# A change to a kernel

A Trainium2 kernel in raw Bass. Each change is traced through the code before it is run; then its result is given, and at the end why.

## The inputs

From the reference program:

~~~python
D_MODEL = 1024
BATCH = 1
SEQ = 512
DEPTH = 2
CHUNK = 128
A_GROUPS = 4
A_GROUP_DIM = 128
A_WIDTH = A_GROUPS * A_GROUP_DIM
DIL_WINDOWS = (128, 512, 2048)
DIL_RATES = (1, 4, 16)
N_DIL = 3
B_HEADS = 8
B_HEAD_DIM = 64
B_WIDTH = B_HEADS * B_HEAD_DIM
ROPE_DIM = B_HEAD_DIM // 4
ROPE_THETA = 500000.0
C_WIDTH = 512
C_KERNEL = 31
D_WIDTH = 512
D_KERNEL = 3
D_FF = -(-8 * D_MODEL // (3 * 256)) * 256
EPS = 1e-6
NEG_INF = -1e30
AB_IN = 2 * A_WIDTH + 3 * N_DIL * B_HEADS * B_HEAD_DIM
AB_OUT = A_WIDTH + B_WIDTH
CD_IN = 2 * C_WIDTH + 3 * D_WIDTH
CD_OUT = C_WIDTH + D_WIDTH
N_AB = (DEPTH + 1) // 2
N_CD = DEPTH // 2
kernel_name = 'hybrid_gmlp_dilattn_conformer_shortconv'
_drawn_inputs = setup_inputs
def setup_inputs(seed: int = 0) -> dict:
    key = jax.random.key(seed)
    ks = jax.random.split(key, 24)
    f32 = jnp.float32
    def nrm(k, shape, scale):
        return jax.random.normal(k, shape, f32) * scale
    def gain(k, shape):
        return 1.0 + 0.05 * jax.random.normal(k, shape, f32)
    return {
        'x': jax.random.normal(ks[0], (BATCH, SEQ, D_MODEL), f32),
        'ab_norm_g': gain(ks[1], (N_AB, D_MODEL)),
        'ab_w_in': nrm(ks[2], (N_AB, D_MODEL, AB_IN), D_MODEL ** -0.5),
        'sgu_norm_g': gain(ks[3], (N_AB, A_WIDTH)),
        'sgu_norm_b': nrm(ks[4], (N_AB, A_WIDTH), 0.02),
        'sgu_w': nrm(ks[5], (N_AB, A_GROUPS, CHUNK, CHUNK), 0.5 * CHUNK ** -0.5),
        'sgu_bias': gain(ks[6], (N_AB, A_GROUPS, CHUNK)),
        'q_norm_g': gain(ks[7], (N_AB, N_DIL, B_HEAD_DIM)),
        'k_norm_g': gain(ks[8], (N_AB, N_DIL, B_HEAD_DIM)),
        'ab_w_out': nrm(ks[9], (N_AB, AB_OUT, D_MODEL), AB_OUT ** -0.5),
        'cd_norm_g': gain(ks[10], (N_CD, D_MODEL)),
        'cd_w_in': nrm(ks[11], (N_CD, D_MODEL, CD_IN), D_MODEL ** -0.5),
        'conv_c_w': nrm(ks[12], (N_CD, C_KERNEL, C_WIDTH), C_KERNEL ** -0.5),
        'conv_c_b': nrm(ks[13], (N_CD, C_WIDTH), 0.02),
        'c_ln_g': gain(ks[14], (N_CD, C_WIDTH)),
        'c_ln_b': nrm(ks[15], (N_CD, C_WIDTH), 0.02),
        'conv_d_w': nrm(ks[16], (N_CD, D_KERNEL, D_WIDTH), D_KERNEL ** -0.5),
        'cd_w_out': nrm(ks[17], (N_CD, CD_OUT, D_MODEL), CD_OUT ** -0.5),
        'ffn_norm_g': gain(ks[18], (DEPTH, D_MODEL)),
        'ffn_w_gate': nrm(ks[19], (DEPTH, D_MODEL, D_FF), D_MODEL ** -0.5),
        'ffn_w_up': nrm(ks[20], (DEPTH, D_MODEL, D_FF), D_MODEL ** -0.5),
        'ffn_w_down': nrm(ks[21], (DEPTH, D_FF, D_MODEL), D_FF ** -0.5),
    }
def setup_inputs(seed=0):
    import zlib
    import numpy as np
    out = dict(_drawn_inputs(seed))
    spreads = {}
    factors = {'sgu_norm_g': 5.646,
     'sgu_norm_b': 26.966,
     'q_norm_g': 8.0,
     'k_norm_g': 8.0,
     'conv_c_b': 4.637,
     'c_ln_g': 3.362,
     'c_ln_b': 8.0,
     'sgu_bias': 3.072}
    for name, (base, spread) in spreads.items():
        noise = np.random.default_rng([zlib.crc32(name.encode()), seed]).standard_normal(out[name].shape)
        drawn = base * np.exp(spread * noise) if base else spread * noise
        out[name] = __import__('jax').numpy.asarray(drawn.astype(out[name].dtype))
    for name, factor in factors.items():
        out[name] = (out[name] * factor).astype(out[name].dtype)
    return out
~~~

## The kernel

This version passes the check below. Parts that the changes do not touch are left out, as marked.

~~~python
from contextlib import ExitStack
import concourse.bass as bass
from concourse import mybir
F32 = mybir.dt.float32
F32R = mybir.dt.float32r
I32 = mybir.dt.int32
ALU = mybir.AluOpType
ACT = mybir.ActivationFunctionType
P = 128
T = 512
D = 1024
KD = D // P
FF = 2816
NF = FF // P
TB = T // P
HALF = NF // 2
PAIRS = 4
NB_SLOTS = 9
A_SLOTS = 8
AB_SLOTS = A_SLOTS + NB_SLOTS * PAIRS + NB_SLOTS
GU_SLOTS = 2 * NF
DN_SLOTS = 2 * KD
CD_SLOTS = 20
CDO_SLOTS = 8
C_TAPS = 31
D_TAPS = 3
KEYS = T + 2 * P
EPS = 1e-6
# ... lines 29 to 31 left out
S_FFN0 = AB_SLOTS
S_DN0 = S_FFN0 + GU_SLOTS
S_CD = S_DN0 + DN_SLOTS
S_FFN1 = S_CD + CD_SLOTS + CDO_SLOTS
S_DN1 = S_FFN1 + GU_SLOTS
V_QK = 0
V_AB, V_F0, V_CD, V_F1 = 6, 14, 22, 30
V_CW = 38
V_CB = V_CW + 4 * C_TAPS
V_LG = V_CB + 4
V_LB = V_LG + 4
V_DW = V_LB + 4
V_N = V_DW + 4 * D_TAPS
C_ID = 0
# ... lines 46 to 50 left out
MISC = 2
SC = 3
PT = 5
OB = 7
STAT, BC = 7, 6
def build(nc, x_cls, x_nat, w_ab, w_dn0, w_cd, w_dn1, vecs_d, consts_d, rows_d, sguw_d, masks_d, rope_d, out):
    with ExitStack() as ctx:
        def alloc(c, name, shape, dt=F32):
            return c.enter_context(nc.sbuf_tensor(name, shape, dt))
        def sem(name):
            return ctx.enter_context(nc.semaphore(name))
        xres = alloc(ctx, "xres", [P, KD, T])
        xg_hi = alloc(ctx, "xg_hi", [P, KD, T], F32R)
        xg_lo = alloc(ctx, "xg_lo", [P, KD, T], F32R)
# ... lines 65 to 67 left out
        sq_acc = alloc(ctx, "sq_acc", [P, T])
        sq_buf = alloc(ctx, "sq_buf", [P, 2, T])
        tmp = alloc(ctx, "tmp", [P, 2, T])
        vecs = alloc(ctx, "vecs", [P, V_N])
# ... lines 72 to 82 left out
        ident = consts[:, C_ID:C_ID + P]
        with ExitStack() as ab:
# ... lines 85 to 91 left out
            with ExitStack() as a:
                vg = alloc(a, "vg", [P, 4, T])
# ... lines 94 to 104 left out
        with ExitStack() as ffn:
            h_hi = alloc(ffn, "h_hi", [P, NF, T], F32R)
            h_lo = alloc(ffn, "h_lo", [P, NF, T], F32R)
            g_act = alloc(ffn, "g_act", [P, 2, T])
        with ExitStack() as cd:
            ccat_hi = alloc(cd, "ccat_hi", [P, KD, T], F32R)
            ccat_lo = alloc(cd, "ccat_lo", [P, KD, T], F32R)
            c_in = alloc(cd, "c_in", [P, 4, T])
            c_acc = alloc(cd, "c_acc", [P, 4, T])
            c_gate = alloc(cd, "c_gate", [P, 2, T])
            c_sig = alloc(cd, "c_sig", [P, 2, T])
# ... lines 116 to 126 stand in the diff
        dve = sem("dve")
        xh_ready, xg_ready, sq_ready, sq_used = sem("xh_ready"), sem("xg_ready"), sem("sq_ready"), sem("sq_used")
        stat_ready, rstd_tok, bc_ready, rstd_ready = (
            sem(n) for n in ("stat_ready", "rstd_tok", "bc_ready", "rstd_ready"))
        a_lin, gelu_done, sguw_masked, vt_ready, ln_ready, mix_ready, cat_f, cat_h, cat_l = (
            sem(n) for n in ("a_lin", "gelu_done", "sguw_masked", "vt_ready", "ln_ready", "mix_ready",
                             "cat_f", "cat_h", "cat_l"))
        qkv_used, qk_cur_ready = sem("qkv_used"), sem("qk_cur_ready")
        scores_ready, scores_used, exp_done, probs_ready, pt_ready, pt_out, pv_done = (
            sem(n) for n in ("scores_ready", "scores_used", "exp_done", "probs_ready", "pt_ready", "pt_out",
                             "pv_done"))
        misc_ready, misc_used, rq_ready = sem("misc_ready"), sem("misc_used"), sem("rq_ready")
        out_ready, out_used = sem("out_ready"), sem("out_used")
        up_used, lin_ready, silu_done, h_f, h_h, h_ready, dn_used = (
# ... lines 141 to 146 stand in the diff
            return raw[:, (s % 3) * KD * P:(s % 3 + 1) * KD * P]
        def raw_late(q, tiles):
            return raw[:, (q % 4) * HALF * P:((q % 4) * HALF + tiles) * P]
        def hi_lo_ab(s):
            o = (s % 3) * 16 * P
            return split[:, o:o + KD * P], split[:, o + KD * P:o + 2 * KD * P]
        def hi_lo_late(q, tiles):
            o = (q % 2) * 22 * P
            return split[:, o:o + tiles * P], split[:, o + tiles * P:o + 2 * tiles * P]
# ... lines 156 to 161 left out
        def _(sp):
            def load(dst, src, s_):
                sp.dma_start(dst, src).then_inc(s_, 16)
# ... lines 165 to 177 stand in the diff
            with sp.Fori(1, 6) as i:
                for b in range(3):
                    sp.wait_ge(lo_ready, 3 * i + (b - 2))
                    slot(w_ab, 3 * i + b, raw_ab(b), raw3[b])
            sp.wait_ge(xg_ready, KD)
            sp.wait_ge(sq_used, KD)
# ... lines 184 to 211 left out
        def _(pool):
# ... lines 213 to 215 left out
            def lo_part(s, src, hi_lo):
                hi, lo = hi_lo
                pool.wait_ge(hi_ready, s + 1)
                pool.tensor_tensor(lo, src, hi.bitcast(F32), ALU.subtract).then_inc(lo_ready, 1)
            with pool.Fori(0, 17) as i:
                for b in range(3):
# ... lines 222 to 254 stand in the diff
                if s >= 3:
                    act.wait_ge(slot_done, s - 2)
                act.activation(hi_lo_ab(s)[0], raw_ab(s), ACT.Copy).then_inc(hi_ready, 1)
                act.wait_ge(a_lin, j + 1)
                dst = vg[:, j, :] if j < 4 else u[:, j - 4, :]
                act.activation(natural(dst), classes(tmp[:, j % 2, :]), ACT.Gelu).then_inc(gelu_done, 1)
# ... lines 261 to 274 left out
            def pair_stage(st, attn, proj=True):
                for j in range(NB_SLOTS):
# ... lines 277 to 280 left out
                    if attn and j < 8:
                        attention_softmax(j, n)
                    if not (isinstance(st, int) and s + 2 >= AB_SLOTS):
                        act.wait_ge(raw3[(j + 1) % 3], 16 * (3 * st + (S_PAIR + j + 2) // 3 + 1))
# ... lines 285 to 291 stand in the diff
                        bank = MISC if j == 8 else j % 2
                        if j < 6:
                            if attn:
                                act.wait_ge(qk_cur_ready, 6 * st)
                            act.activation(qk_next[:, j, :], ps[:, bank, :], ACT.Copy)
                            if j >= 2:
                                act.wait_ge(misc_ready, misc_ssq(st, j // 2 - 1, attn))
# ... lines 299 to 303 left out
                        else:
                            if j == 6 and attn:
                                act.wait_ge(misc_ready, misc_base(st, attn) + 3)
                            act.activation(v_raw[:, j - 6, :], ps[:, bank, :], ACT.Copy).then_inc(qkv_used, 1)
                if attn:
                    concat_hi(st + 3, 4 + st, tmp[:, 0, :])
            pair_stage(0, False)
# ... lines 311 to 330 stand in the diff
                    for h in range(2):
                        f = 2 * i + (f0 + h)
                        act.wait_ge(lin_ready, f + 1)
                        act.activation(g_act[:, 0, :], tmp[:, 0, :], ACT.Silu).then_inc(silu_done, 1)
                        for e in range(2):
                            b = 2 * h + e + 3
                            tiles = next_tiles if last and b >= 4 else KD
                            hi_late(4 * i + (s0 + b), b % 4, tiles, 64 * 0 + 16 * (i + (q0 // 4 + b // 4 + 1)))
                            if e == 0:
                                act.wait_ge(h_f, f + 1)
                                dst = h_hi[:, f - f0, :] if isinstance(i, int) else \
                                    h_hi[:, bass.ds(2 * i + h, 1), :].rearrange("p a t -> p (a t)")
                                act.activation(dst, g_act[:, 1, :], ACT.Copy).then_inc(h_h, 1)
                n = GU_SLOTS // 4
# ... lines 345 to 368 stand in the diff
                    n_cat += 1
                if q == 21:
                    for i in range(4):
                        act.wait_ge(xc_ready, i + 1)
                        act.wait_ge(sq_used, 3 * KD + i - 1)
                        act.activation(sq_buf[:, i % 2, :], c_acc[:, i, :], ACT.Square).then_inc(sq_ready, 1)
                if q == 22:
                    for i in range(4):
                        act.wait_ge(cn_ready, i + 1)
                        act.activation(c_in[:, i, :], c_acc[:, i, :], ACT.Silu, scale=vecs[:, V_LG + i:V_LG + i + 1],
                                       bias=vecs[:, V_LB + i:V_LB + i + 1]).then_inc(csilu_done, 1)
# ... lines 380 to 394 stand in the diff
        def _(pe):
            def passes(out_, hi, lo, t, m_hi, m_lo, first, last):
                w_hi, w_lo = hi[:, t * P:(t + 1) * P], lo[:, t * P:(t + 1) * P]
                pe.matmul(out_, w_hi, m_hi, start=first, stop=False)
                pe.matmul(out_, w_hi, m_lo, start=False, stop=False)
                return pe.matmul(out_, w_lo, m_hi, start=False, stop=last)
            def project(s, hi_lo, bank, act_hi, act_lo, kts=range(KD), ready=None):
                pe.wait_ge(lo_ready, s + 1)
                for t, k in enumerate(kts):
                    if ready is not None:
                        pe.wait_ge(ready[0], ready[1] + k + 1)
                    last = passes(ps[:, bank, :], *hi_lo, t, act_hi[:, k, :], act_lo[:, k, :], t == 0,
                                  t == len(kts) - 1)
                last.then_inc(slot_done, 1)
            def norm_sums(which, mean_col):
                pe.wait_ge(sq_used, (8, 16, 24, 28, 36)[which - 1])
                for r in range(TB):
                    last = pe.matmul(ps[:, STAT, r:r + 1], sq_acc[:, r * P:(r + 1) * P],
                                     consts[:, mean_col:mean_col + 1], start=True, stop=True)
                last.then_inc(stat_ready, 1)
            def norm_spread(which):
                pe.wait_ge(rstd_tok, which)
                for r in range(TB):
                    last = pe.transpose(ps[:, BC, r * P:(r + 1) * P],
                                        rstd_t[:, r:r + 1].to_broadcast([P, P]), ident)
                last.then_inc(bc_ready, 1)
# ... lines 421 to 432 stand in the diff
                rows_ = slice(64 * h, 64 * h + 64)
                cls = slice(r * P, (r + 1) * P)
                if j:
# ... lines 436 to 440 left out
            def turn(n):
                pe.wait_ge(probs_ready, n + 1)
                for c in range(KEYS // P):
                    last = pe.transpose(probsT[:, c * P:(c + 1) * P], prob[:, c * P:(c + 1) * P], ident)
                last.then_inc(pt_ready, 1)
            def weigh(j, n):
# ... lines 447 to 449 left out
                for c, (g, blk) in enumerate(blocks):
                    last = pe.matmul(ps[64 * h:64 * h + 64, OB, r * P:(r + 1) * P],
# ... lines 452 to 472 left out
            def head_spread(b, t, k, st):
                misc_done_before(k)
                pe.wait_ge(rq_ready, 3 * st + b + 1)
                for r in range(TB):
                    c = (t * TB + r) * 2
                    last = pe.transpose(ps[:, MISC, r * P:(r + 1) * P],
                                        wide[:, c * 64:(c + 2) * 64], ident)
                last.then_inc(misc_ready, 1)
            def pair_stage(st, attn, proj=True):
                base = misc_base(st, attn)
                nv = 3 if attn else 0
                for j in range(NB_SLOTS):
# ... lines 485 to 495 left out
                    if attn and j == 1:
                        turn_v(2, st, base + 2)
                    if proj:
                        if j in (2, 4, 6):
                            head_sums(j // 2 - 1, base + nv + 3 * (j // 2 - 1), st)
# ... lines 501 to 513 stand in the diff
                            pe.wait_ge(qkv_used, 9 * st + j - 1)
# ... lines 515 to 521 stand in the diff
                            pe.wait_ge(qkv_used, 9 * st)
                        else:
# ... lines 524 to 535 stand in the diff
                            for c in range(TB):
                                last = pe.matmul(ps[:, SC + g, c * P:(c + 1) * P], vg[:, c, g * P:(g + 1) * P],
                                                 sguw[:, g, :], start=True, stop=True)
                            last.then_inc(mix_ready, 1)
                    if attn and j >= 1:
# ... lines 541 to 552 left out
            for n in range(KD):
                pe.wait_ge(out_used, max(KD, 6 + n))
                last = passes(ps[:, n % 3, :], hi, lo, n, cat_hi[:, KD - 1, :], cat_lo[:, KD - 1, :], True, True)
                last.then_inc(out_ready if n < KD - 1 else slot_done, 1)
            def gate_up(s0, q0, f0, which):
                def body(i, first):
                    for b in range(4):
                        if not first:
                            pe.wait_ge(up_used if b % 2 else lin_ready, 2 * i + (f0 + b // 2 - 1))
                        elif b == 0:
# ... lines 563 to 569 stand in the diff
                    body(i, False)
            xg_base = {2: KD, 3: 2 * KD, 4: 3 * KD}
            norm_index = {2: 2, 3: 3, 4: 5}
            def down(s1, f0, n0):
                def body(i, first):
                    for b in range(4):
                        bank = 4 + b // 2
# ... lines 577 to 588 stand in the diff
                body(0, True)
                with pe.Fori(1, DN_SLOTS // 4) as i:
                    body(i, False)
            gate_up(S_FFN0, 0, 0, 2)
            down(S_DN0, 0, 0)
            e = 0
            pe.wait_ge(dn_used, KD)
            for q in range(CD_SLOTS):
                if e >= 6:
# ... lines 598 to 604 stand in the diff
                q = CD_SLOTS + m
                hi, lo = hi_lo_late(q, KD)
                pe.wait_ge(lo_ready, S_CD + q + 1)
                for n in range(2):
                    pe.wait_ge(cd_used, e - 5)
                    for t in range(4):
                        last = passes(ps[:, e % 6, :], hi, lo, 4 * n + t, ccat_hi[:, 4 * half + t, :],
                                      ccat_lo[:, 4 * half + t, :], t == 0, t == 3)
                    if n == 0:
                        last.then_inc(cdo_ready, 1)
# ... lines 615 to 621 stand in the diff
                last.then_inc(mean_ready, 1)
            pe.wait_ge(ccat_l, 4)
            out_slot(0, 1)
# ... lines 625 to 636 left out
        def _(v):
            order = [0, 0]
            def link(ins, fence=True):
                order[1] += 1
                ins.then_inc(dve, 1)
                if fence:
                    v.wait_ge(dve, order[0] + order[1])
            def gate():
                link(v.memset(gate_cell[:], 0.0), fence=False)
            def rsqrt(n):
                m, y, t, h = (z[:, 0:n] for z in (st_m, st_y, st_t, st_h))
                link(v.tensor_scalar(t.bitcast(I32), m.bitcast(I32), 1, None, ALU.logical_shift_right), fence=False)
                link(v.tensor_scalar(h, m, -0.5, None, ALU.mult))
                link(v.tensor_scalar(y.bitcast(I32), t.bitcast(I32), -1.0, MAGIC, ALU.mult, ALU.add))
                for _ in range(3):
# ... lines 652 to 663 stand in the diff
                rsqrt(TB)
                v.tensor_copy(rstd_t[:], st_y[:, 0:TB]).then_inc(rstd_tok, 1)
                if spread:
                    v.wait_ge(bc_ready, which)
# ... lines 668 to 694 stand in the diff
                gate()
                v.tensor_tensor_reduce(out=sm[:], in0=scores, in1=masks[:, j % TB, :], scale=-0.125, scalar=BIG,
                                       op0=ALU.add, op1=ALU.min, accum_out=nmax[:, j % 2:j % 2 + 1])\
# ... lines 698 to 706 left out
            def head_factors(b, k):
# ... lines 708 to 710 left out
                for t in range(2):
                    ins = v.tensor_tensor(m4[:, t, :, :],
# ... lines 713 to 715 left out
                ins = v.tensor_scalar(st_m[:, 0:16], st_m[:, 0:16], EPS, None, ALU.add)
# ... lines 717 to 753 left out
            def pair_stage(st, attn, proj=True):
                base = misc_base(st, attn)
                nv = 3 if attn else 0
                for j in range(NB_SLOTS):
# ... lines 758 to 773 left out
                    if proj and j in (3, 5, 7):
                        rotate((j - 3) // 2)
                    if attn and j == 0:
                        v_out(1, base + 1)
# ... lines 778 to 784 stand in the diff
                        if j == 0:
                            v.wait_ge(xnat_loaded, 16)
                        v.tensor_tensor(xres[:, j, :], xres[:, j, :], ps[:, j % 2, :], ALU.add).then_inc(out_used, 1)
                if proj:
# ... lines 789 to 810 left out
            def gmlp_gate():
                for g in range(4):
# ... lines 813 to 816 left out
                    bias = rows[:, 2, g * P:(g + 1) * P].unsqueeze(1).to_broadcast([P, TB, P])
# ... lines 818 to 831 left out
            with v.Fori(1, PAIRS) as st:
                order[0], order[1] = (st - 1) * per + start, 0
                pair_stage(st, True)
                assert order[1] == per, order[1]
            order[0], order[1] = 0, start + 3 * per
            pair_stage(PAIRS, True, proj=False)
# ... lines 838 to 844 stand in the diff
                        f = 2 * i + (f0 + h)
                        v.wait_ge(slot_done, 4 * i + (s0 + 2 * h + 1))
                        scaled(tmp[:, 0, :], 2 * h).then_inc(lin_ready, 1)
                        v.wait_ge(slot_done, 4 * i + (s0 + 2 * h + 2))
                        scaled(tmp[:, 1, :], 2 * h + 1).then_inc(up_used, 1)
                        v.wait_ge(up_used, f + 1)
                        v.wait_ge(silu_done, f + 1)
                        v.tensor_tensor(g_act[:, 1, :], g_act[:, 0, :], tmp[:, 1, :], ALU.mult).then_inc(h_f, 1)
# ... lines 853 to 892 stand in the diff
                scaled(tmp[:, i % 2, :], (2 * i) % 6).then_inc(cd_used, 1)
                v.wait_ge(slot_done, S_CD + 2 * i + 2)
                if i >= 2:
# ... lines 896 to 902 stand in the diff
                v.wait_ge(slot_done, S_CD + b + 1)
                scaled(tmp[:, 0, :], b % 6).then_inc(cd_used, 1)
                conv_steps(CONV_STEP, 4)
                v.wait_ge(slot_done, S_CD + b + 2)
                scaled(tmp[:, 1, :], (b + 1) % 6).then_inc(cd_used, 1)
                v.wait_ge(cd_used, b + 2)
# ... lines 909 to 925 left out
            def add_out(m):
                nonlocal e
                for n in range(2):
                    if n == 0:
                        v.wait_ge(cdo_ready, m + 1)
                    else:
                        v.wait_ge(slot_done, S_CD + CD_SLOTS + m + 1)
# ... lines 933 to 945 stand in the diff
            v.wait_ge(bc_ready, 4)
            for i in range(4):
                v.tensor_tensor(c_acc[:, i, :], c_acc[:, i, :], ps[:, BC, :], ALU.mult).then_inc(cn_ready, 1)
            for i in range(4):
# ... lines 950 to 960 stand in the diff
CONV_EARLY = 10
CONV_STEP = 6
def misc_base(st, attn):
    return 9 + 12 * (st - 1) if attn else 0
# ... lines 965 to 969 left out
def kernel(**inputs):
# ... lines 971 to 977 left out
    def slot(w, c, ks=k8):
        return _tiles(w, [c] * len(ks), ks)
# ... lines 980 to 996 left out
    def down(layer):
        w = a["ffn_w_down"][layer]
        return np.stack([slot(w, 128 * n, list(range(HALF * h, HALF * h + HALF))) for n in range(8) for h in range(2)])
    w_ab = np.stack(slots + gate_up(0))
# ... lines 1001 to 1012 left out
    x_cls = np.ascontiguousarray(x.reshape(128, KD, 128, 4).transpose(0, 1, 3, 2).reshape(128, KD, T))
# ... lines 1014 to 1021 left out
    vecs = np.concatenate(qk + [cols(a["ab_norm_g"][0]), cols(a["ffn_norm_g"][0]), cols(a["cd_norm_g"][0]),
                                cols(a["ffn_norm_g"][1]), taps(a["conv_c_w"][0]), cols(a["conv_c_b"][0]),
                                cols(a["c_ln_g"][0]), cols(a["c_ln_b"][0]), taps(a["conv_d_w"][0])], axis=1)
# ... lines 1025 to 1056 left out
    for name in arrays:
        arrays[name] = np.ascontiguousarray(arrays[name])
        args.append(nc.dram_tensor(name, arrays[name].shape, _mybir.dt.float32, kind="ExternalInput").ap())
# ... lines 1060 to 1064 left out
~~~

## The check

Each version is built for the chip and then run in the instruction-level simulator with its race detector on. The run must end, and the outputs must be finite and agree with the reference within bounds. A version can fail by a data race, a semaphore race, a deadlock, NaN or inf, wrong values, a read of memory that it has not written, or a refusal by the build. The simulator fills memory that was never written with NaN and refuses most reads of bytes that still belong to an earlier tile.

## Change 1, to the kernel above

~~~diff
--- before.py
+++ after.py
@@ -116,11 +116,13 @@
             d_y = alloc(cd, "d_y", [P, 2, T])
             d_z = alloc(cd, "d_z", [P, 2, T])
             d_out = alloc(cd, "d_out", [P, 2, T])
+            prods = alloc(cd, "prods", [P, 3, T])
         ps = ctx.enter_context(nc.psum_tensor("ps", [P, 8, T], F32))
         scores = ps[:, SC:SC + 2, :].rearrange("p b t -> p (b t)")[:, 0:KEYS]
         probsT = ps[:, PT:PT + 2, :].rearrange("p b t -> p (b t)")[:, 0:KEYS]
-        x_loaded, xnat_loaded, const_loaded, a_loaded, rope_loaded, masks_loaded = (
-            sem(n) for n in ("x_loaded", "xnat_loaded", "const_loaded", "a_loaded", "rope_loaded", "masks_loaded"))
+        x_loaded = [sem(f"x_loaded_{k}") for k in range(KD)]
+        vecs_loaded, xnat_loaded, const_loaded, a_loaded, rope_loaded, masks_loaded = (
+            sem(n) for n in ("vecs_loaded", "xnat_loaded", "const_loaded", "a_loaded", "rope_loaded", "masks_loaded"))
         raw3 = [sem(f"raw3_{i}") for i in range(3)]
         raw4 = [sem(f"raw4_{i}") for i in range(4)]
         hi_ready, lo_ready, slot_done = sem("hi_ready"), sem("lo_ready"), sem("slot_done")
@@ -141,6 +143,7 @@
             sem(n) for n in ("up_used", "lin_ready", "silu_done", "h_f", "h_h", "h_ready", "dn_used"))
         cd_used, cgate_act, ccat_f, ccat_h, ccat_l, conv, mean_ready, xc_ready = (
             sem(n) for n in ("cd_used", "cgate_act", "ccat_f", "ccat_h", "ccat_l", "conv", "mean_ready", "xc_ready"))
+        c_ready, prod_ready, prod_added = sem("c_ready"), sem("prod_ready"), sem("prod_added")
         cn_ready, csilu_done, cdo_ready, stored = (
             sem(n) for n in ("cn_ready", "csilu_done", "cdo_ready", "stored"))
         def raw_ab(s):
@@ -165,13 +168,14 @@
             def slot(dram, index, dst, s_):
                 load(dst, dram[index, :, :] if isinstance(index, int) else
                      dram[bass.ds(index, 1), :, :].rearrange("a p n -> p (a n)"), s_)
-            load(vecs[:], vecs_d, const_loaded)
             slot(w_ab, 0, raw_ab(0), raw3[0])
+            load(vecs[:], vecs_d, vecs_loaded)
             for k in range(KD):
-                load(xres[:, k, :], x_cls[:, k, :], x_loaded)
+                load(xres[:, k, :], x_cls[:, k, :], x_loaded[k])
+                if k in (3, 7):
+                    s = k // 4 + 1
+                    slot(w_ab, s, raw_ab(s), raw3[s])
             load(consts[:], consts_d, const_loaded)
-            for s in (1, 2):
-                slot(w_ab, s, raw_ab(s), raw3[s])
             load(sguw[:], sguw_d, a_loaded)
             load(rows[:], rows_d, a_loaded)
             load(rope[:], rope_d, rope_loaded)
@@ -222,33 +226,51 @@
                     lo_part(3 * i + b, raw_ab(b), hi_lo_ab(b))
             for s in (51, 52):
                 lo_part(s, raw_ab(s), hi_lo_ab(s))
-            for start, n, tiles in ((S_FFN0, GU_SLOTS, KD), (S_DN0, DN_SLOTS, HALF),
-                                    (S_CD, CD_SLOTS + CDO_SLOTS + GU_SLOTS, KD), (S_DN1, DN_SLOTS, HALF)):
+            def lo_phase(start, n, tiles):
                 with pool.Fori(0, n // 4) as i:
                     for b in range(4):
                         lo_part(4 * i + (start + b), raw_late(b, tiles), hi_lo_late(b, tiles))
+            lo_phase(S_FFN0, GU_SLOTS, KD)
+            lo_phase(S_DN0, DN_SLOTS, HALF)
+            d = 1
+            for q in range(20):
+                lo_part(S_CD + q, raw_late(q, KD), hi_lo_late(q, KD))
+                for _ in range(2 if q >= 3 else 0):
+                    if d < C_TAPS:
+                        pool.wait_ge(prod_ready, d + 1)
+                        if d > 1:
+                            pool.wait_ge(prod_added, d - 1)
+                        pool.tensor_tensor(c_acc[:, 0, d:T], c_acc[:, 0, d:T], prods[:, d % 3, 0:T - d], ALU.add)\
+                            .then_inc(prod_added, 1)
+                        d += 1
+            assert d == C_TAPS
+            lo_phase(S_CD + 20, CDO_SLOTS + GU_SLOTS, KD)
+            lo_phase(S_DN1, DN_SLOTS, HALF)
         @block.scalar
         def _(act):
             def hi_late(s, q, tiles, fills):
                 act.wait_ge(raw4[q % 4], fills)
                 act.wait_ge(slot_done, s - 1)
                 act.activation(hi_lo_late(q, tiles)[0], raw_late(q, tiles), ACT.Copy).then_inc(hi_ready, 1)
-            def norm_tiles(which, col):
-                for k in range(KD):
-                    if which == 0:
-                        act.wait_ge(x_loaded, 16 * KD)
-                    act.activation(xg_hi[:, k, :], xres[:, k, :], ACT.Identity,
-                                   scale=vecs[:, col + k:col + k + 1]).then_inc(xh_ready, 1)
-                for k in range(KD):
-                    m = KD * which + k
-                    if m >= 2:
-                        act.wait_ge(sq_used, m - 1)
-                    act.activation(sq_buf[:, k % 2, :], xres[:, k, :], ACT.Square).then_inc(sq_ready, 1)
-            act.wait_ge(const_loaded, 32)
-            for s in range(2):
+            def x_hi(k, col):
+                gain = vecs[:, col + k:col + k + 1]
+                act.activation(xg_hi[:, k, :], xres[:, k, :], ACT.Identity, scale=gain).then_inc(xh_ready, 1)
+            def x_square(k, h, m):
+                if m >= 2:
+                    act.wait_ge(sq_used, m - 1)
+                act.activation(sq_buf[:, h, :], xres[:, k, :], ACT.Square).then_inc(sq_ready, 1)
+            def first_hi(s):
                 act.wait_ge(raw3[s], 16)
                 act.activation(hi_lo_ab(s)[0], raw_ab(s), ACT.Copy).then_inc(hi_ready, 1)
-            norm_tiles(0, V_AB)
+            first_hi(0)
+            act.wait_ge(vecs_loaded, 16)
+            for k in range(KD):
+                act.wait_ge(x_loaded[k], 16)
+                x_hi(k, V_AB)
+                if k == 4:
+                    first_hi(1)
+            for k in range(KD):
+                x_square(k, k % 2, k)
             for j in range(A_SLOTS):
                 s = j + 2
                 act.wait_ge(raw3[s % 3], 16 * (s // 3 + 1))
@@ -285,7 +307,7 @@
                         act.wait_ge(slot_done, s)
                         act.activation(hi_lo_ab(j + 1)[0], raw_ab(j + 1), ACT.Copy).then_inc(hi_ready, 1)
                     if proj:
-                        if not attn and j == 4:
+                        if not attn and j == 6:
                             for g in range(4):
                                 concat_hi(g, g + 1, tmp[:, g % 2, :])
                         act.wait_ge(slot_done, s + 1)
@@ -311,20 +333,13 @@
             with act.Fori(1, PAIRS) as st:
                 pair_stage(st, True)
             pair_stage(PAIRS, True, proj=False)
-            def ffn(layer, s0, which, col, q0, f0):
-                for q in range(2):
-                    hi_late(s0 + q, q, KD, 16 * ((q0 + q) // 4 + 1))
-                if which is not None:
-                    for k in range(KD):
-                        act.wait_ge(x_final[which], x_count[which] + k + 1)
-                        act.activation(xg_hi[:, k, :], xres[:, k, :], ACT.Identity,
-                                       scale=vecs[:, col + k:col + k + 1]).then_inc(xh_ready, 1)
-                    for k in range(KD):
-                        m = KD * which + k
-                        act.wait_ge(sq_used, m - 1)
-                        act.activation(sq_buf[:, k % 2, :], xres[:, k, :], ACT.Square).then_inc(sq_ready, 1)
-            x_final = {1: out_used, 2: dn_used, 3: cd_used}
-            x_count = {1: 8, 2: 0, 3: 28}
+            hi_late(S_FFN0, 0, KD, 16)
+            for k in range(KD):
+                act.wait_ge(out_used, KD + k + 1)
+                x_hi(k, V_F0)
+            hi_late(S_FFN0 + 1, 1, KD, 16)
+            for k in range(KD):
+                x_square(k, k % 2, KD + k)
             def gate_up(s0, q0, f0, next_tiles):
                 hi_late(s0 + 2, 2, KD, 16 * (q0 // 4 + 1))
                 def body(i, last):
@@ -345,24 +360,55 @@
                 with act.Fori(0, n - 1) as i:
                     body(i, False)
                 body(n - 1, True)
-            def down(s1, q1):
-                with act.Fori(0, DN_SLOTS // 4 - 1) as i:
+            def down(s1, q1, col=None, m0=0):
+                def body(i, last):
                     for b in range(3, 7):
-                        hi_late(4 * i + (s1 + b), b % 4, HALF, 16 * (i + (q1 // 4 + b // 4 + 1)))
-                hi_late(s1 + DN_SLOTS - 1, 3, HALF, 16 * (q1 // 4 + DN_SLOTS // 4))
-            ffn(0, S_FFN0, 1, V_F0, 0, 0)
+                        tiles = HALF if b == 3 or not last else KD
+                        if b == 3 or not last or col is not None:
+                            hi_late(4 * i + (s1 + b), b % 4, tiles, 16 * (i + (q1 // 4 + b // 4 + 1)))
+                        if col is not None and b in (3, 5):
+                            n = 2 * i + (b - 3) // 2
+                            act.wait_ge(dn_used, n + 1)
+                            x_hi(n, col)
+                            x_square(n, (b - 3) // 2, n + m0)
+                        if last and b == 5:
+                            break
+                for i in range(DN_SLOTS // 4):
+                    body(i, i == DN_SLOTS // 4 - 1)
             gate_up(S_FFN0, 0, 0, HALF)
-            down(S_DN0, GU_SLOTS)
+            down(S_DN0, GU_SLOTS, V_CD, 2 * KD)
             q_cd = GU_SLOTS + DN_SLOTS
-            ffn(1, S_CD, 2, V_CD, q_cd, 0)
-            n_sig = n_cat = 0
+            n_cat = 0
+            products = [0]
+            def pool_tap():
+                d = products[0]
+                if d == C_TAPS:
+                    return
+                w = V_CW + C_TAPS - 1 - d
+                if d == 0:
+                    act.wait_ge(c_ready, 1)
+                    act.activation(c_acc[:, 0, :], c_in[:, 0, :], ACT.Identity, scale=vecs[:, w:w + 1],
+                                   bias=vecs[:, V_CB:V_CB + 1]).then_inc(prod_ready, 1)
+                else:
+                    if d > 3:
+                        act.wait_ge(prod_added, d - 3)
+                    act.activation(prods[:, d % 3, :], c_in[:, 0, :], ACT.Identity, scale=vecs[:, w:w + 1])\
+                        .then_inc(prod_ready, 1)
+                products[0] += 1
             for q in range(CD_SLOTS + CDO_SLOTS):
                 if q < 8 and q % 2:
                     i = q // 2
                     act.wait_ge(cd_used, 2 * i + 2)
                     act.activation(c_sig[:, i % 2, :], c_gate[:, i % 2, :], ACT.Sigmoid).then_inc(cgate_act, 1)
-                if q + 2 < CD_SLOTS + CDO_SLOTS:
-                    hi_late(S_CD + q + 2, (q + 2) % 4, KD, 16 * ((q_cd + q + 2) // 4 + 1))
+                hi_late(S_CD + q + 2, (q + 2) % 4, KD, 16 * ((q_cd + q + 2) // 4 + 1))
+                if 1 <= q < 17:
+                    for _ in range(2):
+                        pool_tap()
+                if q >= 24:
+                    for k in (2 * (q - 24), 2 * (q - 24) + 1):
+                        act.wait_ge(cd_used, 28 + k + 1)
+                        x_hi(k, V_F1)
+                        x_square(k, k % 2, 3 * KD + 4 + k)
                 if 8 <= q < 20 and (q - 8) % 3 == 2:
                     act.wait_ge(ccat_f, n_cat + 1)
                     act.activation(ccat_hi[:, 4 + n_cat, :], d_out[:, n_cat % 2, :], ACT.Copy).then_inc(ccat_h, 1)
@@ -380,15 +426,6 @@
                         act.wait_ge(csilu_done, i + 1)
                         act.activation(ccat_hi[:, i, :], c_in[:, i, :], ACT.Copy).then_inc(ccat_h, 1)
             q_f1 = q_cd + CD_SLOTS + CDO_SLOTS
-            for q in range(2):
-                hi_late(S_FFN1 + q, q, KD, 16 * ((q_f1 + q) // 4 + 1))
-            for k in range(KD):
-                act.wait_ge(cd_used, 28 + k + 1)
-                act.activation(xg_hi[:, k, :], xres[:, k, :], ACT.Identity,
-                               scale=vecs[:, V_F1 + k:V_F1 + k + 1]).then_inc(xh_ready, 1)
-            for k in range(KD):
-                act.wait_ge(sq_used, 3 * KD + 4 + k - 1)
-                act.activation(sq_buf[:, k % 2, :], xres[:, k, :], ACT.Square).then_inc(sq_ready, 1)
             gate_up(S_FFN1, q_f1, NF, HALF)
             down(S_DN1, q_f1 + GU_SLOTS)
         @block.tensor
@@ -421,12 +458,12 @@
             def norm(which, mean_col=C_1024):
                 norm_sums(which, mean_col)
                 norm_spread(which)
-            pe.wait_ge(const_loaded, 32)
             for j in range(A_SLOTS):
-                if j >= 2:
-                    pe.wait_ge(a_lin, j - 1)
-                project(j, hi_lo_ab(j), j % 2, xg_hi, xg_lo, ready=(xg_ready, 0) if j == 0 else None)
-                if j == 0:
+                if j >= 5:
+                    pe.wait_ge(a_lin, j - 4)
+                project(j, hi_lo_ab(j), j % 5, xg_hi, xg_lo, ready=(xg_ready, 0) if j == 0 else None)
+                if j == 2:
+                    pe.wait_ge(const_loaded, 16)
                     norm(1)
             def score(j, n):
                 h, r = divmod(j, TB)
@@ -501,13 +538,6 @@
                         if j in (3, 5, 7):
                             b = (j - 3) // 2
                             head_spread(b, 1, base + nv + 3 * b + 2, st)
-                        if not attn and j == 0:
-                            pe.wait_ge(gelu_done, 4)
-                            for c in range(TB):
-                                for g in range(4):
-                                    last = pe.transpose(ps[:, SC + c, g * P:(g + 1) * P],
-                                                        vg[:, g, c * P:(c + 1) * P], ident)
-                                last.then_inc(vt_ready, 1)
                         if j == 8:
                             misc_done_before(base + nv + 9)
                         elif j >= 2:
@@ -515,7 +545,7 @@
                         elif attn:
                             pe.wait_ge(qkv_used, 9 * st - 3 + j + 1)
                         else:
-                            pe.wait_ge(a_lin, A_SLOTS - 1 + j)
+                            pe.wait_ge(a_lin, 6 + j)
                         project(s, hi_lo_ab(S_PAIR + j), MISC if j == 8 else j % 2, xg_hi, xg_lo)
                     if not proj and j < 8:
                         if j < 2:
@@ -524,12 +554,20 @@
                             pe.wait_ge(out_used, j - 1)
                         project(s, hi_lo_ab(S_PAIR + j), j % 2, cat_hi, cat_lo, kts=range(KD - 1),
                                 ready=(cat_l, 0) if j == 0 else None)
+                    if proj and not attn and j == 0:
+                        pe.wait_ge(gelu_done, 4)
+                        pe.wait_ge(a_lin, A_SLOTS)
+                        for c in range(TB):
+                            for g in range(4):
+                                last = pe.transpose(ps[:, SC + c, g * P:(g + 1) * P],
+                                                    vg[:, g, c * P:(c + 1) * P], ident)
+                            last.then_inc(vt_ready, 1)
                     if attn and j == 0:
                         turn_v(1, st, base + 1)
                     if proj and j in (2, 4, 6):
                         b = j // 2 - 1
                         head_spread(b, 0, base + nv + 3 * b + 1, st)
-                    if proj and not attn and j == 3:
+                    if proj and not attn and j == 5:
                         pe.wait_ge(ln_ready, 4)
                         pe.wait_ge(sguw_masked, 1)
                         for g in range(4):
@@ -563,7 +601,7 @@
                             pe.wait_ge(*((out_used, 2 * KD) if which == 2 else (cd_used, CD_SLOTS + 2 * CDO_SLOTS)))
                         project(4 * i + (s0 + b), hi_lo_late(b, KD), b, xg_hi, xg_lo,
                                 ready=(xg_ready, xg_base[which]) if first and b == 0 else None)
-                        if first and b == 0:
+                        if first and b == 2:
                             norm(norm_index[which])
                 body(0, True)
                 with pe.Fori(1, GU_SLOTS // 4) as i:
@@ -577,12 +615,12 @@
                         hi, lo = hi_lo_late(b, HALF)
                         s_ = 4 * i + (s1 + b)
                         pe.wait_ge(lo_ready, s_ + 1)
-                        if first and b == 0:
-                            pe.wait_ge(h_ready, f0 + NF)
                         if not first and b % 2 == 0:
                             pe.wait_ge(dn_used, 2 * i + (n0 + b // 2 - 1))
                         for t in range(HALF):
                             k = (b % 2) * HALF + t
+                            if first and b < 2:
+                                pe.wait_ge(h_ready, f0 + k + 1)
                             last = passes(ps[:, bank, :], hi, lo, t, h_hi[:, k, :], h_lo[:, k, :], k == 0,
                                           k == NF - 1)
                         last.then_inc(slot_done, 1)
@@ -598,7 +636,7 @@
                     pe.wait_ge(cd_used, e - 5)
                 project(S_CD + q, hi_lo_late(q, KD), e % 6, xg_hi, xg_lo, ready=(xg_ready, 2 * KD) if q == 0 else None)
                 e += 1
-                if q == 0:
+                if q == 3:
                     norm(3)
             def out_slot(m, half):
                 nonlocal e
@@ -615,7 +653,8 @@
                     e += 1
                 last.then_inc(slot_done, 1)
             def channel_mean():
-                pe.wait_ge(conv, 4 * C_TAPS)
+                pe.wait_ge(conv, 3 * C_TAPS)
+                pe.wait_ge(prod_added, C_TAPS - 1)
                 for i in range(4):
                     last = pe.matmul(ps[:, BC, :], consts[:, C_AVG:C_AVG + P], c_acc[:, i, :], start=(i == 0),
                                      stop=(i == 3))
@@ -652,12 +691,12 @@
                     link(v.tensor_tensor(t, y, y, ALU.mult))
                     link(v.tensor_tensor(t, t, h, ALU.mult))
                     link(v.scalar_tensor_tensor(out=y, in0=t, scalar=1.5, in1=y, op0=ALU.add, op1=ALU.mult))
-            def norm_lo(which, col):
-                for k in range(KD):
-                    v.wait_ge(xh_ready, KD * which + k + 1)
-                    v.scalar_tensor_tensor(out=xg_lo[:, k, :], in0=xres[:, k, :], scalar=vecs[:, col + k:col + k + 1],
-                                           in1=xg_hi[:, k, :].bitcast(F32), op0=ALU.mult, op1=ALU.subtract)\
-                        .then_inc(xg_ready, 1)
+            def x_lo(k, col, count):
+                gain = vecs[:, col + k:col + k + 1]
+                v.wait_ge(xh_ready, count)
+                v.scalar_tensor_tensor(out=xg_lo[:, k, :], in0=xres[:, k, :], scalar=gain,
+                                       in1=xg_hi[:, k, :].bitcast(F32), op0=ALU.mult, op1=ALU.subtract)\
+                    .then_inc(xg_ready, 1)
             def norm_finish(which, spread=True):
                 v.wait_ge(stat_ready, which)
                 link(v.tensor_scalar(st_m[:, 0:TB], ps[:, STAT, 0:TB], EPS, None, ALU.add))
@@ -668,27 +707,27 @@
                     v.tensor_copy(rstd_b[:], ps[:, BC, :]).then_inc(rstd_ready, 1)
                     v.wait_ge(rstd_ready, rstd_count[which])
             rstd_count = {1: 1, 2: 2, 3: 3, 5: 4}
-            def norm(which, index, col, sq_first):
-                norm_lo(which, col)
-                add_squares_done(KD, sq_first)
-                norm_finish(index)
-            def add_squares_done(count, first):
-                for k in range(count):
-                    v.wait_ge(sq_ready, first + k + 1)
-                    src = sq_buf[:, k % 2, :]
-                    ins = v.tensor_copy(sq_acc[:], src) if k == 0 else v.tensor_tensor(sq_acc[:], sq_acc[:], src, ALU.add)
-                    ins.then_inc(sq_used, 1)
-                    v.wait_ge(sq_used, first + k + 1)
+            def add_square(h, m, restart=False):
+                v.wait_ge(sq_ready, m + 1)
+                if restart:
+                    v.tensor_copy(sq_acc[:], sq_buf[:, h, :]).then_inc(sq_used, 1)
+                else:
+                    v.wait_ge(sq_used, m)
+                    v.tensor_tensor(sq_acc[:], sq_acc[:], sq_buf[:, h, :], ALU.add).then_inc(sq_used, 1)
             def scaled(dst, bank):
                 return v.tensor_tensor(dst, ps[:, bank, :], rstd_b[:], ALU.mult)
-            v.wait_ge(const_loaded, 32)
-            norm(0, 1, V_AB, 0)
+            v.wait_ge(vecs_loaded, 16)
+            for k in range(KD):
+                x_lo(k, V_AB, k + 1)
+            for k in range(KD):
+                add_square(k % 2, k, restart=(k == 0))
+            norm_finish(1)
             link(v.tensor_tensor(rstd_t2[:], rstd_t[:], rstd_t[:], ALU.mult))
             for j in range(A_SLOTS):
                 v.wait_ge(slot_done, j + 1)
                 if j >= 2:
                     v.wait_ge(gelu_done, j - 1)
-                scaled(tmp[:, j % 2, :], j % 2).then_inc(a_lin, 1)
+                scaled(tmp[:, j % 2, :], j % 5).then_inc(a_lin, 1)
             def scores_to_softmax(j, n):
                 v.wait_ge(masks_loaded, 16)
                 v.wait_ge(scores_ready, n + 1)
@@ -778,7 +817,7 @@
                     if proj and j in (2, 4, 6):
                         b = j // 2 - 1
                         head_scale(b, 0, base + nv + 3 * b + 1)
-                    if proj and not attn and j == 4:
+                    if proj and not attn and j == 6:
                         gmlp_gate()
                     if not proj and j < 8:
                         v.wait_ge(slot_done, S_PAIR + 9 * st + j + 1)
@@ -838,7 +877,11 @@
             for n in range(KD):
                 v.wait_ge(*((out_ready, n + 1) if n < KD - 1 else (slot_done, AB_SLOTS)))
                 v.tensor_tensor(xres[:, n, :], xres[:, n, :], ps[:, n % 3, :], ALU.add).then_inc(out_used, 1)
-            v.wait_ge(out_used, 2 * KD)
+                if n >= 1:
+                    x_lo(n - 1, V_F0, KD + n)
+            x_lo(KD - 1, V_F0, 2 * KD)
+            for k in range(KD):
+                add_square(k % 2, KD + k, restart=(k == 0))
             def gate_up(s0, f0):
                 with v.Fori(0, NF // 2) as i:
                     for h in range(2):
@@ -853,40 +896,36 @@
                         v.wait_ge(h_h, f + 1)
                         hi, lo = (z[:, bass.ds(2 * i + h, 1), :].rearrange("p a t -> p (a t)") for z in (h_hi, h_lo))
                         v.tensor_tensor(lo, g_act[:, 1, :], hi.bitcast(F32), ALU.subtract).then_inc(h_ready, 1)
-            def down(s1, n0):
-                with v.Fori(0, KD // 2) as i:
-                    for h in range(2):
-                        v.wait_ge(slot_done, 4 * i + (s1 + 2 * h + 2))
-                        x_ = xres[:, bass.ds(2 * i + h, 1), :].rearrange("p a t -> p (a t)")
-                        v.tensor_tensor(x_, x_, ps[:, 4 + h, :], ALU.add).then_inc(dn_used, 1)
-            norm(1, 2, V_F0, KD)
+            def down(s1, n0, col=None, m0=0):
+                for n in range(KD):
+                    v.wait_ge(slot_done, s1 + 2 * n + 2)
+                    v.tensor_tensor(xres[:, n, :], xres[:, n, :], ps[:, 4 + n % 2, :], ALU.add).then_inc(dn_used, 1)
+                    if col is not None:
+                        x_lo(n, col, m0 + n + 1)
+                        add_square(n % 2, m0 + n, restart=(n == 0))
+            norm_finish(2)
             gate_up(S_FFN0, 0)
-            down(S_DN0, 0)
-            v.wait_ge(dn_used, KD)
-            norm(2, 3, V_CD, 2 * KD)
-            taps = [0]
-            plan = []
-            for pair in (0, 2):
-                for d in range(C_TAPS):
-                    plan += [(pair, d), (pair + 1, d)]
+            down(S_DN0, 0, V_CD, 2 * KD)
+            norm_finish(3)
+            steps = {i: [] for i in range(1, 4)}
             def conv_steps(count, ready):
-                while count and taps[0] < len(plan):
-                    i, d = plan[taps[0]]
-                    if i >= ready:
+                while count:
+                    open_ = [i for i in range(1, ready) if len(steps[i]) < C_TAPS]
+                    if not open_:
                         return
+                    i = min(open_, key=lambda t: steps[t][-1] if steps[t] else -1)
+                    d = len(steps[i])
                     w = V_CW + i * C_TAPS + C_TAPS - 1 - d
-                    k = taps[0]
-                    if k >= 2:
-                        v.wait_ge(conv, k - 1)
                     if d == 0:
                         ins = v.tensor_scalar(c_acc[:, i, :], c_in[:, i, :], vecs[:, w:w + 1],
                                               vecs[:, V_CB + i:V_CB + i + 1], ALU.mult, ALU.add)
                     else:
+                        v.wait_ge(conv, steps[i][-1])
                         ins = v.scalar_tensor_tensor(out=c_acc[:, i, d:T], in0=c_in[:, i, 0:T - d],
                                                      scalar=vecs[:, w:w + 1], in1=c_acc[:, i, d:T], op0=ALU.mult,
                                                      op1=ALU.add)
                     ins.then_inc(conv, 1)
-                    taps[0] += 1
+                    steps[i].append(sum(map(len, steps.values())) + 1)
                     count -= 1
             for i in range(4):
                 v.wait_ge(slot_done, S_CD + 2 * i + 1)
@@ -896,7 +935,8 @@
                     v.wait_ge(cgate_act, i - 1)
                 scaled(c_gate[:, i % 2, :], (2 * i + 1) % 6).then_inc(cd_used, 1)
                 v.wait_ge(cgate_act, i + 1)
-                link(v.tensor_tensor(c_in[:, i, :], tmp[:, i % 2, :], c_sig[:, i % 2, :], ALU.mult))
+                v.tensor_tensor(c_in[:, i, :], tmp[:, i % 2, :], c_sig[:, i % 2, :], ALU.mult).then_inc(c_ready, 1)
+                v.wait_ge(c_ready, i + 1)
                 conv_steps(CONV_EARLY if i >= 1 else 0, i + 1)
             for i in range(4):
                 b = 8 + 3 * i
@@ -933,13 +973,14 @@
                     t = 2 * (m % 4) + n
                     v.tensor_tensor(xres[:, t, :], xres[:, t, :], ps[:, e % 6, :], ALU.add).then_inc(cd_used, 1)
                     e += 1
-            conv_steps(len(plan), 4)
+            conv_steps(3 * C_TAPS, 4)
             add_out(0)
             add_out(1)
             v.wait_ge(mean_ready, 1)
             for i in range(4):
                 v.tensor_tensor(c_acc[:, i, :], c_acc[:, i, :], ps[:, BC, :], ALU.subtract).then_inc(xc_ready, 1)
-            add_squares_done(4, 3 * KD)
+            for i in range(4):
+                add_square(i % 2, 3 * KD + i, restart=(i == 0))
             add_out(2)
             norm_finish(4, spread=False)
             add_out(3)
@@ -950,11 +991,14 @@
                 v.wait_ge(ccat_h, 4 + i + 1)
                 v.tensor_tensor(ccat_lo[:, i, :], c_in[:, i, :], ccat_hi[:, i, :].bitcast(F32), ALU.subtract)\
                     .then_inc(ccat_l, 1)
-            v.wait_ge(cd_used, CD_SLOTS + 8)
             for m in range(4, 8):
+                v.wait_ge(cd_used, e - 6)
                 add_out(m)
-            v.wait_ge(cd_used, CD_SLOTS + 16)
-            norm(3, 5, V_F1, 3 * KD + 4)
+                for k in (2 * m - 8, 2 * m - 7):
+                    x_lo(k, V_F1, 3 * KD + k + 1)
+                for k in (2 * m - 8, 2 * m - 7):
+                    add_square(k % 2, 3 * KD + 4 + k, restart=(k == 0))
+            norm_finish(5)
             gate_up(S_FFN1, NF)
             down(S_DN1, KD)
 LOOP_STEPS = 8 * 2 + 3 * (2 + 12 + 5)
~~~

### Trace

**Step 1. Hunks in order.**
- Allocations: `prods` [P, 3, T]; `x_loaded` becomes eight semaphores; `vecs_loaded`, `c_ready`, `prod_ready`, `prod_added` are new.
- SP: `vecs` gets its own semaphore; weight slots 1 and 2 are loaded after x tiles 3 and 7; `consts` follows.
- Pool: `lo_phase`, with the adds of 30 taps into `c_acc[:, 0]` between the lo parts of CD slots 3 to 19.
- ACT: `x_hi`, `x_square`, `first_hi`; concat moved to j == 6; the next norm's tiles folded into `down` and into the CD tail; `pool_tap` writes `prods`.
- PE: A slots on five banks; `norm(1)` at j == 2; vt transposes after the j = 0 projection; mix at j == 5; gate_up norm at b == 2; `h_ready` per tile; `norm(3)` at q == 3; new waits for the channel mean.
- DVE: `x_lo`, `add_square`; unrolled `down`; conv for groups 1 to 3 only; interleaved norm 5; gate at j == 6.

**Step 2. Start-up.** ACT runs `first_hi(0)`, waits `vecs_loaded` 16, then each `x_loaded[k]` 16. Slot 1 is issued after tile 3, so `first_hi(1)` at k == 4 has its load coming. PE takes `project(0..2)` before `norm(1)`. Does the hi of slot 2 wait on the norm? In ACT's A loop at j = 0, s = 2: the hi copy comes before `act.wait_ge(a_lin, j + 1)` and `s >= 3` is false, so it needs nothing from the norm. PE waits `const_loaded` 16 before the statistics use `consts`. The start runs through.

**Step 3. Five banks.** Slot j on bank j % 5, with j >= 5 waiting `a_lin` j - 4: slot 5 waits for 1 (bank 0 drained), slot 7 for 3 (bank 2 drained). Pair slots 0 and 1 wait for 6 and 7, which are the drains of slots 5 and 6. The vt transposes, on banks 3 to 6, wait for `a_lin` 8. Bank 2's last A user is slot 7, also covered by that 8 before `head_sums` at j == 2. All reuse is ordered.

**Step 4. Gate at j == 6.** Could ACT's concat block what DVE needs before `gmlp_gate`? DVE at j = 6 first does `head_scale`, which needs PE's spread after `project` of j = 6. ACT copied the hi of that slot in iteration j = 5, and the hi of j = 7 stands before the concat. PE mixes at j == 5, before that. Some of the lines between are left out; the printed ones give no cycle.

**Step 5. Norm 2 and FFN 0.** ACT issues hi of S_FFN0 and S_FFN0 + 1, with `x_hi` on `out_used` 9 to 16 and the squares with m = 8 to 15. DVE's `x_lo(n - 1)` waits `xh_ready` KD + n, which matches. PE runs `norm(2)` after b == 2. ACT issues S_FFN0 + 2 as the first line of `gate_up`, before any wait for `lin_ready`; that wait is the first that needs rstd. Three slots are thus in reach without the norm, and exactly three are asked for. This closes.

**Step 6. Down 0.** PE waits `h_ready` f0 + k + 1 for k = 0 to 21 over b = 0, 1. ACT for i = 0: b = 3 waits `slot_done` S_DN0 + 2, then `dn_used` 1, whose drain needs only slot_done S_DN0 + 2. b = 5 waits S_DN0 + 4, then `dn_used` 2. Square halves are 0 and 1, matching DVE's n % 2; m = 16 + n. For the last trip, i = 3: b = 3 is slot S_DN0 + 15, b = 4 is S_DN0 + 16 = S_CD, b = 5 is S_CD + 1, then `break`. So ACT leaves `down` having issued the hi copies of S_CD and S_CD + 1 only.

**Step 7. Norm 3 at q == 3: who supplies slot S_CD + 3?** PE now reads
`if q == 3: norm(3)`, after `project(S_CD + 3, ...)`, which begins with `pe.wait_ge(lo_ready, s + 1)`, that is S_CD + 4. Pool's `lo_part` for it waits `hi_ready` S_CD + 4.
ACT's CD loop:
- q = 0: the `q % 2` branch is skipped, and `hi_late(S_CD + 2)` waits `slot_done` S_CD + 1, which PE's project 0 meets. hi_ready reaches S_CD + 3.
- q = 1: i = 0, and `act.wait_ge(cd_used, 2)` comes first, then the sigmoid, and only afterwards `hi_late(S_CD + 3, ...)`.

`cd_used` is raised by DVE's `scaled(...)` in the CD phase. DVE's order is `down(S_DN0, 0, V_CD, 2 * KD)`, `norm_finish(3)`, then the loop with the first `scaled`. `norm_finish(3)` opens with `v.wait_ge(stat_ready, which)`, value 3. Norms 1 and 2 have raised it to 2; the third comes from `norm_sums(3)` inside `norm(3)`, which PE reaches after project 3.
The cycle is: PE project 3 → Pool lo of S_CD + 3 → ACT hi of S_CD + 3 → `cd_used` 2 → DVE `norm_finish(3)` → `stat_ready` 3 → PE after project 3.

**Step 8. Can anything break the cycle?** Could `cd_used` already hold 2? Its printed increments are all in the CD phase and in `add_out`, all behind `norm_finish(3)` on DVE's queue. Could another place copy S_CD + 3's hi? `down`'s last body stops at b == 5 (S_CD + 1), and q = 0 gives S_CD + 2. ACT cannot pass its wait, since the Trainium skill's page on PSUM has the ScalarE and VectorE queues strictly FIFO. With `norm(3)` at q == 0 the loop was open, since project 0 needed only S_CD. Here the stop does not depend on timing.

**Step 9. Pool taps, briefly.** ACT product d uses `prods[d % 3]` and waits `prod_added` d - 3, the add that read that slot. Pool's add d waits `prod_ready` d + 1 and the previous add. ACT makes 2 × 16 = 32 calls for 31 products; Pool has 2 × 17 = 34 places for 30 adds, so the assert holds. `c_acc[:, 0]` is written by product 0 before the first add, because prod_ready 2 follows it. No fault is found, though the run never gets that far.

**Step 10. Tail and space.** Norm 5 uses m = 28 + k on both engines. `prods` adds 6 KiB per partition; the total cannot be formed because allocations are left out.

**Step 11. Weighing.** Nothing before the CD phase shows a race or an unwritten read in the printed lines. The circular wait of Step 7 holds on every schedule and is met at CD slot 3. The forecast is that the run stops there, with PE on `lo_ready`, Pool on `hi_ready`, ACT on `cd_used` and DVE on `stat_ready`.

Verdict before the run: it deadlocks (chance of passing: 3 in 100).

### Result

The version deadlocked.

~~~text
DeadlockException: Deadlock detected!
simulate(): machine quiescent with 55 timeline(s) still parked — deadlock:
  core 0 I-1222: parked on SemWait { wait: SyncWait { sync_type: semaphore, id: 163, ant_name: Some("cd_used"), wait_mode: sem_ge_imm, wait_value: Some(2), wait_reg: None }, receive_overhead_ns: 8 }
  core 0 I-3724: parked on SemWait { wait: SyncWait { sync_type: semaphore, id: 122, ant_name: Some("lo_ready"), wait_mode: sem_ge_imm, wait_value: Some(117), wait_reg: None }, receive_overhead_ns: 29 }
~~~

## Trying a fix

Step 7 found this cycle. The `lo_ready` wait for 117 is `project(S_CD + 3, ...)`, with `S_CD` = 113; the `cd_used` wait for 2 is ACT's at q = 1. The excerpt shows two of 55 parked timelines. The statistics must precede project 3.

~~~diff
--- before.py
+++ after.py
@@ -637,5 +637,5 @@
                 project(S_CD + q, hi_lo_late(q, KD), e % 6, xg_hi, xg_lo, ready=(xg_ready, 2 * KD) if q == 0 else None)
                 e += 1
-                if q == 3:
+                if q == 2:
                     norm(3)
             def out_slot(m, half):
~~~

Projects 0 to 2 need hi copies that ACT issues before its first `cd_used` wait, so `norm(3)` is reached and DVE can drain slots 0 and 1. Banks 6 and 7 stay apart from `e % 6`, and `sq_used` 24 comes from the down phase. The newly reached Pool taps and norm 5 tail trace without a cycle; left-out lines there keep some risk of a hidden race. Chance of passing: 87 in 100.

The patched version passed the check.

The patched version passed, so the circular wait is gone and no second fault showed in the check; it was not run on a chip. The patch cures the fault and gives up one slot of the delay that the change wanted before `norm(3)`. The cause's "must precede project 3" is too strong: by the code, `hi_late(...)` placed ahead of ACT's `cd_used` wait would also open the cycle, with the norm left at q == 3.

## Why change 1 failed

The deciding rule comes from the code: a wait blocks everything later in its engine's stream, so a cycle closes when each awaited increment lies behind another blocked wait. Before the change `norm(3)` followed q == 0 and needed slot S_CD alone, so ACT's order of sigmoid first and hi copy second was harmless. A chip would hang as well, since these are plain semaphore waits that no timing can satisfy.

The trace in hindsight. The forecast was right. Step 7 decided it, and Step 8 ruled out any other source of `cd_used` 2 or of the hi copy. Step 4 holds one false detail: in pair iteration j ACT copies the hi of slot j + 2, not j + 1 (the guard tests `s + 2 >= AB_SLOTS`, and the A loop has already copied up to slot 9). So the hi of j = 6 comes in iteration 4, and the hi of j = 8 is the one before the concat. Its conclusion of no cycle is unharmed, as ACT runs further ahead than it said. The Pool and DVE waits named in Step 11 stand in the printed code, but the message excerpt does not show them parked. That both engines stopped there follows from the code and is not shown by the message. Step 4 rested partly on left-out lines, and Steps 9 and 10 concern code that the failing run could not settle in full. The patched version leaves all of these as they were and passed, which bears out their conclusions under the check.

To carry over. When a step whose result other engines wait for is moved later in one engine's stream, list every wait that stream must now pass first, here the one for each weight slot. Check that no engine supplying those waits must first wait on something that needs the moved step's result.
